# A change to a kernel

A Trainium2 kernel in raw Bass. Each change is traced through the code before it is run; then its result is given, and at the end why.

## The inputs

From the reference program:

~~~python
D_MODEL = 1024
BATCH = 1
SEQ = 512
DEPTH = 2
CHUNK = 64
RMS_EPS = 1e-6
DN_WIDTH = D_MODEL // 2
DN_DHEAD = 128
DN_HEADS = DN_WIDTH // DN_DHEAD
DN_CONV = 4
SA_WIDTH = D_MODEL // 4
SA_DHEAD = 64
SA_HEADS = SA_WIDTH // SA_DHEAD
SA_DKV = SA_DHEAD
IDX_HEADS = 4
IDX_DHEAD = 64
IDX_TOPK_MAX = 256
Q_BLOCK = 128
HG_WIDTH = D_MODEL // 4
HG_DHEAD = 64
HG_HEADS = HG_WIDTH // HG_DHEAD
D_MIX = DN_WIDTH + SA_WIDTH + HG_WIDTH
D_FF = 2816
FFN_CONV = 3
SPLIT_SIZES = (DN_WIDTH, DN_WIDTH, DN_WIDTH, DN_WIDTH, DN_HEADS, DN_HEADS,
               SA_WIDTH, SA_DKV, SA_DKV, IDX_HEADS * IDX_DHEAD, IDX_DHEAD, IDX_HEADS,
               HG_WIDTH, HG_WIDTH, HG_WIDTH, HG_WIDTH)
D_IN = sum(SPLIT_SIZES)
SPLIT_POINTS = tuple(int(p) for p in np.cumsum(SPLIT_SIZES)[:-1])
HEAD_DIM = 64
LRU_WIDTH = D_MODEL // 2
LRU_BLOCKS = LRU_WIDTH // HEAD_DIM
SB_HEADS = D_MODEL // 256
FOX_HEADS = D_MODEL // 256
SB_WIDTH = SB_HEADS * HEAD_DIM
CONV_WIDTH = 4
LRU_C = 8.0
def setup_inputs(seed=0):
    out = dict(first_inputs(seed))
    for name, value in second_inputs(seed + 1).items():
        if name != "x":
            out[name + "_2"] = value
    return out
def setup_inputs(seed=0):
    import zlib
    import numpy as np
    out = dict(_drawn_inputs(seed))
    spreads = {}
    factors = {'hg_lb': 7.337,
     'hg_norm': 2.996,
     'b_fgate_2': 34.216,
     'conv_b_2': 2.889,
     'b_rgate_2': 57.214,
     'b_igate_2': 32.888,
     'g_qk_2': 3.513}
    for name, (base, spread) in spreads.items():
        noise = np.random.default_rng([zlib.crc32(name.encode()), seed]).standard_normal(out[name].shape)
        drawn = base * np.exp(spread * noise) if base else spread * noise
        out[name] = __import__('jax').numpy.asarray(drawn.astype(out[name].dtype))
    for name, factor in factors.items():
        out[name] = (out[name] * factor).astype(out[name].dtype)
    return out
~~~

## The kernel

This version passes the check below. Parts that the changes do not touch are left out, as marked.

~~~python
from contextlib import ExitStack, contextmanager
import concourse.bass as bass
from concourse import mybir
F32 = mybir.dt.float32
F32R = mybir.dt.float32r
I32 = mybir.dt.int32
ALU = mybir.AluOpType
ACT = mybir.ActivationFunctionType
AX = mybir.AxisListType.X
P = 128
T = 512
NT = T // P
# ... lines 13 to 15 left out
C = 64
NC = T // C
# ... lines 18 to 33 left out
HGQ, HGF, HGI, HGG = 2764, 3020, 3276, 3532
# ... lines 35 to 49 left out
HEADS = range(4)
# ... lines 51 to 74 left out
B_TAP, B_DNC, B_DNN, B_HGN, B_LB = 0, 2 * NF, 2 * NF + 48, 2 * NF + 49, 2 * NF + 50
# ... lines 76 to 79 left out
        self.sem = ctx.enter_context(nc.semaphore(name))
# ... lines 81 to 84 left out
    def next(self, eng, n=1):
        at = self.seen.setdefault(id(eng), [0, 0])
        at[1] += n
        eng.wait_ge(self.sem, at[0] + at[1])
# ... lines 89 to 114 left out
def program(nc, a, out):
    ctx = ExitStack()
    with ctx:
        def sb(name, *shape, dt=F32):
            return ctx.enter_context(nc.sbuf_tensor(name, list(shape), dt))
        def ev(name):
            return Event(nc, ctx, name)
        ps = ctx.enter_context(nc.psum_tensor("ps", [P, 8, 512], F32))
# ... lines 123 to 128 left out
        std = sb("std", P, T)
        rstd = sb("rstd", P, T)
        ident = sb("ident", P, P)
# ... lines 132 to 143 left out
        epsc = sb("epsc", P, 1)
# ... lines 145 to 187 left out
        dnT = take(12, T)
        zT = take(4, T)
# ... lines 190 to 195 left out
        hgq = take(2, T)
        hgf = take(2, T)
        hgg = take(2, T)
        hgi = take(NT, 256)
        ol = [rounded("ol1", at[0], 8, T)]
        oT = take(8, T)
        at_bet = at[0]
        bet = take(T)
# ... lines 204 to 227 left out
        gtmp = saqi[:, 0, :]
# ... lines 229 to 238 left out
        qe = [take(T // 2) for m in range(2)]
# ... lines 240 to 243 left out
        hqd, hkd, kdT = wide(kb, 0), wide(kb, 1), wide(kd, 0)
        hgl = sav[:, 0, 0:2 * NC].rearrange("p (q c) -> p q c", q=2)
        hS = arena[:, at_bet:at_bet + 2 * T].rearrange("p (c q d) -> p c q d", c=NC, q=2)
        ho = dnT[:, 9:11, :]
        yT = dnT[:, 0:8, :]
        hk = [saq[:, q, :] for q in range(2)]
        hb = [saqi[:, q, :] for q in range(2)]
        hs = [hgf[:, q, :] for q in range(2)]
        he = [sak, saki]
# ... lines 253 to 267 stand in the diff
        sbq = take(2, T)
        sbk = take(4, T)
# ... lines 270 to 272 left out
        ol.append(rounded("ol2", at[0], 8, T))
# ... lines 274 to 325 left out
        dve_order = ev("dve_order")
        act_order = ev("act_order")
# ... lines 328 to 330 left out
        mm_free = ev("mm_free")
        bc_done = ev("bc_done")
        bc_used = ev("bc_used")
        sq_ready = ev("sq_ready")
        sq_used = ev("sq_used")
        std_done = ev("std_done")
        rec_done = ev("rec_done")
# ... lines 338 to 355 left out
        ix_used = ev("ix_used")
# ... lines 357 to 364 left out
        g_in = ev("g_in")
        g_abs = ev("g_abs")
        g_soft = ev("g_soft")
# ... lines 368 to 383 left out
        hg_eb = ev("hg_eb")
        hg_qd = ev("hg_qd")
        hg_b = ev("hg_b")
        hg_sub = ev("hg_sub")
        hg_exp = ev("hg_exp")
        hg_qk = ev("hg_qk")
        hg_gram = ev("hg_gram")
        hg_pred = ev("hg_pred")
        ah_clear = ev("ah_clear")
        dn_a = ev("dn_a")
        o_more = ev("o_more")
        hg_dec = ev("hg_dec")
        hg_edec = ev("hg_edec")
        hg_kd = ev("hg_kd")
        hg_turn = ev("hg_turn")
        hg_turned = ev("hg_turned")
        hg_ds = ev("hg_ds")
        hg_s = ev("hg_s")
        hg_o = ev("hg_o")
        hg_oc = ev("hg_oc")
        mix_ready = ev("mix_ready")
        o_set = ev("o_set")
        o_hi = ev("o_hi")
        o_lo = ev("o_lo")
# ... lines 408 to 438 left out
        small2_copied = ev("small2_copied")
        small_loaded = ev("small_loaded")
        in_mixers = [bc_done, bc_used, ix_go, s_raw, s_turn, small_hi, small_lo, small_done, v_raw, v_turn, v_copied,
                     conv_done, conv_tap, silu_done, ix_done, ix_relu, ix_used, lg_done, lg_max, at_exp,
                     at_norm, at_turn, at_copied, at_pv, at_out, g_in, g_abs, g_soft, g_cum, g_turn, g_cols,
                     g_ecol, dn_q, dn_p, dn_v, dn_exp, dn_r, rc_ws, rc_u, rc_o, rc_ds, rc_s, rc_oc, hg_ke,
                     hg_eb, hg_qd, o_set, o_hi, o_lo, hg_b, hg_sub, hg_exp, hg_qk, hg_gram, hg_pred, ah_clear, dn_a, o_more, hg_dec, hg_edec,
                     hg_kd, hg_turn, hg_turned, hg_ds, hg_s, hg_o, hg_oc, mix_ready, fx_raw, g_gelu, lr_gates,
                     lr_sig, lr_tanh, lr_y, lr_u, lr_rec, lr_root, nr_used, o2_early, sb_abs, sb_e1, sb_z,
                     sb_sp, sb_l, sb_p, sb_min, sb_exp, sb_w, sb_pv, sb_out, sb_used, ff_in, ff_ln, ff_sel,
                     pad_ready, small2_copied]
        x_in = a["x"]
# ... lines 451 to 464 left out
        def _(sp):
# ... lines 466 to 468 left out
            def slot(halves, i=None):
# ... lines 470 to 475 left out
                for dst, src in halves(p):
                    sp.dma_start(dst, src).then_inc(w_loaded[p].sem, 16)
# ... lines 478 to 508 left out
            def rows(dst, src, part):
                sp.dma_start(dst, src).then_inc(p_loaded[part].sem, 16)
# ... lines 511 to 541 left out
            for l in range(DEPTH):
# ... lines 543 to 552 left out
                    for o in range(DEPTH):
                        rows_2(o, 2)
                slot(lambda p: [(wring[:, p, 0, :, :], w[:, :, SAK:SAK + P])])
# ... lines 556 to 562 stand in the diff
                    slot(cols(wo, c, c + P))
                ffn(at_layer(up1, l), dn1[bass.ds(l, 1)].rearrange("l f d -> (l f) d"))
            for l in range(DEPTH):
# ... lines 566 to 584 left out
        def _(g):
# ... lines 586 to 641 left out
            for l in range(DEPTH):
                for n in range(POOL_SPLITS):
                    p, h = (11 + n // 2) % 2, n % 2
                    if n == POOL_SPLITS - 2:
# ... lines 646 to 650 left out
                        for m in range(BY_POOL, HG_ITEMS):
                            L = LEVELS[m // 2]
# ... lines 653 to 702 left out
        def _(s):
            link = Order(s, act_order)
            n_sq = [0]
            n_norm = [0]
# ... lines 707 to 714 left out
            def split(i=None, whole=False, first=None):
                p, half = place[1] % 2, place[2]
                if half == 0:
                    turn = place[0] + place[1] // 2
                    s.wait_ge(w_loaded[p].sem, (turn + 1 if i is None else turn + i + 1) * 48)
                mm_done.ring(s, 2)
                if first:
                    first()
                s.activation(wh[:, n_split[0] % 2, :, :], wring[:, p, half, :, :], ACT.Copy).then_inc(w_hi.sem, 1)
                n_split[0] += 1
                place[1] += 1 if half or whole else 0
                place[2] = 0 if half or whole else 1
# ... lines 727 to 786 left out
            def softmax(lgb, prb, mxb, smb, pTb, beside=None):
                def exp(i):
# ... lines 789 to 792 left out
                    s.activation(prb[:, i % 4, 0:K], lgb[:, i % 4, 0:K], ACT.Exp, scale=-1.0,
                                 bias=mxb[:, i % 4:i % 4 + 1], accum_out=smb[:, i % 4, 0:1])\
# ... lines 795 to 857 left out
            for l in range(DEPTH):
# ... lines 859 to 875 left out
                def relu(i):
                    ix_done.next(s)
                    if i and i % 4 == 0:
                        ix_used.next(s)
                    K = (i // 4 + 2) * P
                    s.activation(rl[:, i % 4, 0:K], ps[:, 4 + i % 4, 0:K], ACT.Relu).then_inc(ix_relu.sem, 1)
                def tap(j):
                    if j >= 2:
                        s.wait_ge(silu_done.sem, j - 1)
                    s.activation(cbuf[:, j % 2, :], ps[:, j % 4, :], ACT.Copy,
                                 scale=par[:, 1, B_DNC + 36 + j:B_DNC + 37 + j]).then_inc(conv_tap.sem, 1)
# ... lines 887 to 896 stand in the diff
                    split(first=lambda: tap(j) if j < 12 else keep(j))
                    if 1 <= j < 12:
# ... lines 899 to 902 left out
                    if 8 <= j < 16:
                        square(dnT[:, j - 8, :])
                    if j == 13 and not l:
# ... lines 906 to 934 stand in the diff
                        s.activation(hs[q], hs[q], ACT.Ln, scale=lb[:, 1, q:q + 1], bias=lb[:, 2, q:q + 1])\
                            .then_inc(hg_b.sem, 1)
                softmax(lg, pr, mx, sm, pT, rates)
                for q in range(2):
                    s.activation(hk[q], hk_in[q], ACT.Copy, scale=lb[:, 1, q:q + 1]).then_inc(act_order.sem, 1)
                act_order.next(s, 2)
                g_cols.next(s)
                s.activation(egcol[:, :, :], gcol[:, :, 0:4], ACT.Exp).then_inc(g_ecol.sem, 1)
                def decay(m):
                    if m >= HG_ITEMS:
                        return
                    hg_sub.next(s)
# ... lines 947 to 961 stand in the diff
                for h in HEADS:
                    s.wait_ge(dn_v.sem, dn_count("C", h))
                    s.activation(eg[:, h % 2, :], ps[:, dn_bank("G", h), :], ACT.Exp).then_inc(dn_exp.sem, 1)
                    s.activation(decc[h % 2], decc[h % 2], ACT.Exp).then_inc(dn_exp.sem, 1)
                    if h < 2:
                        decay(h)
                for j in range(5):
                    parted(j)
                    decay(j + 2)
                def uw(h, *keys):
                    for key in keys:
                        s.wait_ge(dn_p.sem, dn_count(*key))
                        src = ps[:, dn_bank(*key), :]
                        if key[0] == "U":
                            dst = dnT[:, 8 + key[1], :]
                        else:
                            dst = dnT[:, 4 + 2 * key[1]:6 + 2 * key[1], :]\
                                .rearrange("p h (n e c) -> p h n e c", n=NT, e=2)[:, :, :, key[2], :]
                            src = src.rearrange("p (h n c) -> p h n c", h=2, n=NT)
                        s.activation(dst, src, ACT.Copy).then_inc(dn_a.sem, 1)
                parted(5)
# ... lines 983 to 985 left out
                        decay(7)
                for c in range(NC):
# ... lines 988 to 1005 stand in the diff
                    s.wait_ge(rec_done.sem, n_norm[0])
                    n_norm[0] += 1
                    s.activation(std[0:N, 0:cols], ps[0:N, 7, 0:cols], ACT.Sqrt, bias=epsc[0:N, 0:1], scale=1.0 / n)\
# ... lines 1009 to 1027 stand in the diff
                    o_set.next(s)
                    high_part(oT, k)
                deviation(P, 16, C)
                for k in (6, 7):
                    o_set.next(s)
                    high_part(oT, k)
                def y_square(k):
                    split()
# ... lines 1036 to 1045 left out
            for l in range(DEPTH):
# ... lines 1047 to 1056 left out
                def down_square(d):
                    if d == 1:
                        link(s.activation(hgw[:, 0:4], par[:, 1, B2_LAM:B2_LAM + 4], ACT.Abs))
                        s.activation(hgw[:, 4:8], hgw[:, 0:4], ACT.Exp, scale=-1.0).then_inc(g_abs.sem, 1)
# ... lines 1061 to 1069 left out
                s.activation(wsh[:, :, :], wsm[:, :, :], ACT.Copy).then_inc(small_hi.sem, 1)
                s.preload_act_table_set("natural_log_exp_and_others")
                def gate(j):
                    lr_gates.next(s)
                    s.activation(lr_t[j], ps[:, 5, :], ACT.Sigmoid, bias=par[:, 1, B2_BR + j:B2_BR + j + 1])\
                        .then_inc(act_order.sem, 1)
# ... lines 1076 to 1079 left out
                    s.activation(lr_t[j], lr_t[j], ACT.Tanh, scale=hgw[:, 12 + j:13 + j]).then_inc(lr_tanh.sem, 1)
                for n in range(3, 21):
# ... lines 1082 to 1084 left out
                    if n == 4:
# ... lines 1086 to 1088 left out
                        s.activation(ftmp[0:4, :], ftmp[0:4, :], ACT.Ln, bias=1.0).then_inc(ff_ln.sem, 1)
# ... lines 1090 to 1096 left out
                    if n == 17:
                        for j in range(4):
                            lr_rec.next(s)
                            s.activation(lr_t[j], lr_t[j], ACT.Sqrt).then_inc(lr_root.sem, 1)
# ... lines 1101 to 1176 left out
        def _(pe):
# ... lines 1178 to 1180 left out
            n_sq = [0]
            n_norm = [0]
# ... lines 1183 to 1236 left out
            def first_out(lo, half, ks, begin=False):
                if begin:
                    first[half] = parts_ready(True), bank()
                w, b = first[half]
                for k in ks:
                    m = product(ps[:, b, :], wh[:, w, k, :], hh[:, k, :], wl[:, w, k, :], lo[:, k, :],
                                begin and k == ks[0], k == KD - 1)
                if ks[-1] == KD - 1:
                    m.then_inc(mm_done.sem, 1)
# ... lines 1246 to 1273 left out
            def stair_part(m, n):
                R = NT * n
                sq_ready.next(pe)
                if m == 0 and n_norm[0]:
                    pe.wait_ge(std_done.sem, n_norm[0])
                for t in range(NT):
                    j = NT * m + t
                    i = pe.matmul(ps[0:R, 7, 0:P], stair[:, 31 - j:31 - j + R],
                                  sq[:, n_sq[0] % 4, t * P:(t + 1) * P], start=j == 0, stop=j == R - 1)
                i.then_inc(sq_used.sem, 1)
                n_sq[0] += 1
# ... lines 1285 to 1445 left out
            for l in range(DEPTH):
# ... lines 1447 to 1496 left out
                pe.wait_ge(mm_free.sem, mm_free.seen[id(pe)][0] + mm_free.seen[id(pe)][1] + 2)
                def beside(i):
                    m = i // 2
                    if i % 2 and m < 8:
                        if m == 0:
                            pe.wait_ge(v_copied.sem, 1)
                            pe.wait_ge(rec_done.sem, n_norm[0])
                        else:
                            pe.wait_ge(bc_used.sem, m)
# ... lines 1506 to 1509 left out
                        x.then_inc(bc_done.sem, 1)
# ... lines 1511 to 1514 left out
                    if i == 17:
                        g_cum.next(pe)
                        pe.wait_ge(bc_used.sem, 8)
# ... lines 1518 to 1527 left out
                def ring(*key):
                    n = DN_AT[key]
                    if n >= DN_RING:
                        by, count = DN_DONE[DN_KEYS[n - DN_RING]]
                        pe.wait_ge(dn_a.sem if by == "ACT" else dn_v.sem, count)
# ... lines 1533 to 1561 left out
                def gates(h):
                    pe.matmul(ps[:, ring("G", h), :], hsel[:, h, :], gg[:, :], start=True, stop=True)\
                        .then_inc(dn_p.sem, 1)
# ... lines 1565 to 1578 stand in the diff
                        else:
                            n = 2 * (m % 2) + i
                            k = hk[(m - HG_ITEMS) // 2][:, n * P:(n + 1) * P]
                        g_ = pe.matmul(ps[:, b, i * w:(i + 1) * w], k, q_[:, i * w:(i + 1) * w],
                                       start=True, stop=True)
                    g_.then_inc(hg_gram.sem, 1)
                dn_q.next(pe)
                turn(ring("LA"), lambda n: level[:, 1 + n, :])
                pe.transpose(ps[:, ring("LB"), 0:P], level[:, 5, :], ident[:]).then_inc(dn_p.sem, 1)
# ... lines 1588 to 1640 left out
                pe.wait_ge(dn_a.sem, 8)
                for c in range(NC):
                    r, n, par_ = C * (c % 2), c // 2, c % 2
                    bo = 5 + c % 2
                    for g_ in range(2):
                        pe.wait_ge(rc_s.sem, 1 if c == 0 else 1 + 4 * (c - 1) + 2 * g_ + 2)
                        for h in (2 * g_, 2 * g_ + 1):
                            m = pe.matmul(ps[r:r + C, 1 + g_, (h % 2) * P:(h % 2 + 1) * P],
                                          dnT[:, 4 + h, c * C:(c + 1) * C], S[:, c % 2, h, :], start=True, stop=True)
                        m.then_inc(rc_ws.sem, 1)
                    for g_ in range(2):
                        rc_u.next(pe)
                        if c == NC - 1:
                            continue
                        for h in (2 * g_, 2 * g_ + 1):
# ... lines 1656 to 1661 stand in the diff
                        pe.matmul(ps[:, bo, h * C:(h + 1) * C], S[:, c % 2, h, :], dnT[:, h, c * C:(c + 1) * C],
                                  start=True, stop=False)
                        m = pe.matmul(ps[:, bo, h * C:(h + 1) * C], u[:, par_, h, :], qkm[:, h, n, :],
                                      start=False, stop=True)
# ... lines 1666 to 1702 stand in the diff
                            r = 64 * (h % 2)
                            pe.matmul(ps[r:r + 64, HG_INTRA[q], n * P:(n + 1) * P], hgi[:, n, h * 64:h * 64 + 64],
                                      Ah[q][:, n, r * 2:r * 2 + P], start=True, stop=True)
                def inter(q):
                    for c in range(NC):
                        for r in (0, 64):
# ... lines 1709 to 1720 stand in the diff
                        c = 8 * q + 2 * n
                        i = pe.matmul(ps[:, 7, c:c + 2], sq[:, n_sq[0] % 4, n * P:(n + 1) * P], bdones[:, 0:P:64],
                                      start=True, stop=True)
                    i.then_inc(sq_used.sem, 1)
                    n_sq[0] += 1
                def cast(q):
                    for n in range(NT):
                        for e in range(2):
                            c = 8 * q + 2 * n + e
# ... lines 1730 to 1743 stand in the diff
                cast(1)
                pe.wait_ge(o_more.sem, 2)
                first_out(ol[0], 0, (2, 3))
                first_out(ol[0], 1, (2, 3))
                rest_out(ol[0])
# ... lines 1749 to 1752 left out
            for l in range(DEPTH):
# ... lines 1754 to 1759 left out
                def column_sums(m):
                    sq_ready.next(pe)
                    if m == 0:
                        pe.wait_ge(std_done.sem, n_norm[0])
# ... lines 1764 to 1767 left out
                    i.then_inc(sq_used.sem, 1)
# ... lines 1769 to 1814 left out
                def scores(h):
                    q = h // 2
                    if h == 0:
                        at = mm_free.seen[id(pe)]
                        pe.wait_ge(mm_free.sem, at[0] + at[1] + 4)
# ... lines 1820 to 1892 left out
        def _(v):
# ... lines 1894 to 1907 left out
            n_sq = [0]
            half = [0, 0]
            def split(whole=False):
                p, h = half
                w = n_split[0] % 2
                n_split[0] += 1
                w_hi.next(v)
                v.tensor_tensor(wl[:, w, :, :], wring[:, p, h, :, :], wh[:, w, :, :].bitcast(F32), ALU.subtract)\
                    .then_inc(w_lo.sem, 1)
                if h or whole:
                    v.drain().then_inc(w_free[p].sem, 1)
                    half[:] = [1 - p, 0]
                else:
                    half[1] = 1
# ... lines 1922 to 1930 left out
            def row_roots(n):
                std_done.next(v)
                v.reciprocal(rstd[0:NT * n, 0:P], std[0:NT * n, 0:P]).then_inc(rec_done.sem, 1)
                rec_done.next(v)
# ... lines 1935 to 2000 left out
            def softmax(lgb, prb, mxb, smb, mask, dst, beside=None):
# ... lines 2002 to 2009 left out
                def scale(i):
# ... lines 2011 to 2044 left out
            def ffn(dst, evicted, conv_first=False, ada=False, squares=True, last=False):
# ... lines 2046 to 2049 left out
                def later(i, j, h):
                    act_tap.next(v)
                    b, dst = filled(), conv[:, h, j, :]
# ... lines 2053 to 2057 left out
                def parted(i, j):
                    k = bass.ds(i * (2 * T) + j * T, T)
                    link(v.tensor_copy(ah[:, k], conv[:, 0, j, :]))
                    v.tensor_tensor(al[:, k], conv[:, 0, j, :], ah[:, k].bitcast(F32), ALU.subtract)\
                        .then_inc(act_ready.sem, 1)
# ... lines 2063 to 2165 left out
            for l in range(DEPTH):
# ... lines 2167 to 2212 left out
                v.sem_inc(g_in.sem, 1)
                def choice():
                    for t in range(1, NT):
# ... lines 2216 to 2222 left out
                        v.sem_inc(ix_used.sem, 1)
# ... lines 2224 to 2237 left out
                for j in range(12):
                    conv_tap.next(v)
                    b, dst = filled(), cbuf[:, j % 2, :]
# ... lines 2241 to 2259 left out
                v.wait_ge(silu_done.sem, 13)
                def turned(b, dst):
# ... lines 2262 to 2272 stand in the diff
                        link(v.scalar_tensor_tensor(gg[0:4, :], gg[0:4, :], 0.0, gtmp[0:4, :], ALU.max, ALU.add))
                    if i == 3:
                        turned(2, hgi[:, :, P:2 * P])
# ... lines 2276 to 2281 left out
                    if i % 2 == 0 and 2 <= i < 18:
                        j = i // 2 - 1
                        bc_done.next(v)
                        v.scalar_tensor_tensor(dnT[:, j, :], dnT[:, j, :], P ** -0.5 if j < 4 else 1.0,
                                               ps[:, BESIDE, :], ALU.mult, ALU.mult).then_inc(bc_used.sem, 1)
# ... lines 2287 to 2298 left out
                def exponent(m):
                    if m >= BY_POOL:
                        return
                    L = LEVELS[m // 2]
                    src = hb[m % 2].rearrange("p (n c) -> p n c", c=2 * L)
                    if m >= 2:
                        v.wait_ge(hg_qk.sem, 2 * (m - 1))
                    v.tensor_tensor(he[m % 2].rearrange("p (n c) -> p n c", c=2 * L), src,
                                    src[:, :, L - 1:L].broadcast_to([P, T // (2 * L), 2 * L]), ALU.subtract)\
                        .then_inc(hg_sub.sem, 1)
                def scaled(m):
# ... lines 2310 to 2312 left out
                    v.tensor_tensor(qe[q].rearrange("p (n c) -> p n c", c=L), cut(hgq[:, q, :], L)[:, :, 1, :],
                                    e4[:, :, 1, :], ALU.mult).then_inc(hg_qk.sem, 1)
                    v.tensor_tensor(cut(kk[q], L)[:, :, 0, :], cut(hk[q], L)[:, :, 0, :],
                                    e4[:, :, 0, :], ALU.mult).then_inc(hg_qk.sem, 1)
                def selected(m):
                    v.wait_ge(hg_gram.sem, m + 1)
                    if m >= 2:
                        v.wait_ge(hg_pred.sem, m - 1)
                    if m < HG_ITEMS:
                        i, q = m // 2, m % 2
                        L, src = LEVELS[i], ps[:, GRAM[q], :]
                        dst = Ah[q].rearrange("p n (h b o c) -> p (n h) b o c", h=2, o=2, c=L)
                        mask = level[:, i, :].rearrange("p (b o c) -> p b o c", o=2, c=L)[:, None, :, 1, :]
                        v.copy_predicated(dst[:, :, :, 1, :], mask.bitcast(I32).broadcast_to([P, 8, 64 // L, L]),
# ... lines 2327 to 2333 stand in the diff
                exponent(0)
                exponent(1)
# ... lines 2336 to 2390 left out
                for i in range(1, 6):
# ... lines 2392 to 2406 left out
                    if i == 1:
                        v.wait_ge(ah_clear.sem, 3)
# ... lines 2409 to 2426 left out
                v.wait_ge(dn_a.sem, 8)
# ... lines 2428 to 2430 left out
                for c in range(NC):
# ... lines 2432 to 2438 left out
                    if c == NC - 1:
                        continue
                    if c < NC - 2:
                        scaled(6 + c)
                    for g_ in range(2):
                        rc_ds.next(v)
                        for h in (2 * g_, 2 * g_ + 1):
                            v.scalar_tensor_tensor(S[:, 1 - c % 2, h, :], S[:, c % 2, h, :], egl[:, h, c:c + 1],
# ... lines 2447 to 2468 stand in the diff
                        at_ = ((c - 1) // 2) * P + q * 64
                        i = v.scalar_tensor_tensor(hS[:, c, q, :], hS[:, c - 1, q, :], hgl[:, q, c - 1:c],
                                                   ps[:, STATES[(c - 1) % 2], at_:at_ + 64], ALU.mult, ALU.add)
                    if c < NC - 1:
# ... lines 2473 to 2478 stand in the diff
                                           ps[:, FACTORS[h], :], ALU.mult, ALU.mult).then_inc(bc_used.sem, 1)
                    v.wait_ge(bc_used.sem, 9 + h)
# ... lines 2481 to 2493 stand in the diff
                    v.wait_ge(o_hi.sem, k + 3)
                    v.tensor_tensor(ol[0][:, k, :], oT[:, k, :], hh[:, k, :].bitcast(F32), ALU.subtract)\
                        .then_inc(o_more.sem, 1)
                std_done.next(v)
                v.reciprocal(rstd[:, 0:16], std[:, 0:16]).then_inc(rec_done.sem, 1)
                rec_done.next(v)
                hg_oc.next(v, 2)
                for q in range(2):
# ... lines 2502 to 2504 left out
                    v.tensor_tensor(oT[:, 6 + q, :], ho[:, q, :], hgg[:, q, :], ALU.mult).then_inc(o_set.sem, 1)
# ... lines 2506 to 2525 left out
            for l in range(DEPTH):
# ... lines 2527 to 2612 left out
                def fx_norm(m):
                    dst, src = fxq if m < 2 else fxk, fxraw[:, m, :]
# ... lines 2615 to 2789 left out
~~~

## The check

Each version is built for the chip and then run in the instruction-level simulator with its race detector on. The run must end, and the outputs must be finite and agree with the reference within bounds. A version can fail by a data race, a semaphore race, a deadlock, NaN or inf, wrong values, a read of memory that it has not written, or a refusal by the build. The simulator fills memory that was never written with NaN and refuses most reads of bytes that still belong to an earlier tile.

## Change 1, to the kernel above

~~~diff
--- before.py
+++ after.py
@@ -253,15 +253,14 @@
         hk_in = [oT[:, 6 + q, :] for q in range(2)]
         qm = [oT[:, m, :] for m in range(2)]
         kk = [oT[:, 2 + m, :] for m in range(2)]
-        qm_last = [dnT[:, 4 + m, :] for m in range(4)]
         HG_ITEMS = 2 * len(LEVELS)
         GRAM = (0, 7)
-        GRAM_LAST = (2, 3)
-        FACTORS = (4, 7, 0, 1)
-        STATES = (5, 6)
-        HG_INTRA = (4, 7)
-        HG_INTER = (2, 3)
-        HG_FACTOR = (5, 6)
+        TURNS = (3, 4)
+        FACTORS = (0, 7, 5, 6)
+        STATES = (3, 4)
+        HG_INTRA = (1, 2)
+        HG_INTER = (3, 4)
+        HG_FACTOR = (3, 4)
         at[0] = 0
         uT = take(4, T)
         gT = take(4, T)
@@ -556,7 +555,7 @@
                 slot(cols(w, SAQ, SAQ + P))
                 for c in range(DNQ, DNBA, 2 * P):
                     slot(cols(w, c, c + P))
-                for c in (HGQ, HGF, HGG, HGI):
+                for c in (HGQ, HGG, HGF, HGI):
                     slot(cols(w, c, c + P))
                 wo = at_layer(wo1, l)
                 for c in range(0, D, 2 * P):
@@ -887,10 +886,16 @@
                 def silu(j):
                     conv_done.next(s)
                     s.activation(dnT[:, j, :], cbuf[:, j % 2, :], ACT.Silu).then_inc(silu_done.sem, 1)
-                kept = [zT[:, j, :] for j in range(4)] + [x[:, j, :] for x in (hgq, hgf, hgg) for j in range(2)]
+                kept = [zT[:, j, :] for j in range(4)] + [x[:, j, :] for x in (hgq, hgg) for j in range(2)]
                 def keep(j):
-                    s.activation(kept[j - 12], ps[:, j % 4, :], ACT.Copy if j in (18, 19) else ACT.Silu)\
-                        .then_inc(mm_free.sem, 1)
+                    if j < 20:
+                        s.activation(kept[j - 12], ps[:, j % 4, :], ACT.Silu).then_inc(mm_free.sem, 1)
+                    else:
+                        if j == 20:
+                            s.wait_ge(ix_used.sem, 3)
+                        s.activation(hk_in[j - 20], ps[:, j % 4, :], ACT.Sigmoid, scale=-1.0)
+                        s.activation(hs[j - 20], ps[:, j % 4, :], ACT.Sigmoid)
+                        s.drain().then_inc(mm_free.sem, 1)
                 for j in range(22):
                     if j == 12:
                         silu(11)
@@ -906,29 +911,23 @@
                         s.wait_ge(pt_copied.sem, 3)
                         s.activation(cact[:, :], cs[:, :], ACT.Silu).then_inc(c_act.sem, 1)
                 s.drain().then_inc(silu_done.sem, 1)
+                g_in.next(s)
+                s.activation(bet[0:4, :], bet[0:4, :], ACT.Sigmoid).then_inc(act_order.sem, 1)
+                act_order.next(s)
+                s.wait_ge(sq_used.sem, n_sq[0])
+                s.activation(std[0:32, 0:P], ps[0:32, 7, 0:P], ACT.Sqrt, bias=epsc[0:32, 0:1])\
+                    .then_inc(std_done.sem, 1)
+                n_norm[0] += 1
+                s.preload_act_table_set("natural_log_exp_and_others")
                 raw(cbuf[:, 0, :], 2, 1)
-                g_in.next(s)
                 link(s.activation(head[:, 3:4], head[:, 0:1], ACT.Exp))
                 if not l:
                     s.wait_ge(pt_copied.sem, 4)
                     s.activation(hgw[:, 8:12], hgw[:, 4:8], ACT.Exp).then_inc(c_act.sem, 1)
                 link(s.activation(gtmp[0:4, :], gg[0:4, :], ACT.Abs))
                 link(s.activation(gtmp[0:4, :], gtmp[0:4, :], ACT.Exp, scale=-1.0))
-                link(s.activation(gtmp[0:4, :], gtmp[0:4, :], ACT.Ln, bias=1.0))
-                s.activation(bet[0:4, :], bet[0:4, :], ACT.Sigmoid).then_inc(g_soft.sem, 1)
-                s.wait_ge(ix_used.sem, 3)
-                for q in range(2):
-                    s.activation(hk_in[q], hgf[:, q, :], ACT.Sigmoid, scale=-1.0).then_inc(act_order.sem, 1)
-                act_order.next(s, 2)
-                for q in range(2):
-                    s.activation(hs[q], hgf[:, q, :], ACT.Sigmoid).then_inc(act_order.sem, 1)
-                act_order.next(s, 2)
-                s.wait_ge(sq_used.sem, n_sq[0])
-                s.activation(std[0:32, 0:P], ps[0:32, 7, 0:P], ACT.Sqrt, bias=epsc[0:32, 0:1])\
-                    .then_inc(std_done.sem, 1)
-                n_norm[0] += 1
+                s.activation(gtmp[0:4, :], gtmp[0:4, :], ACT.Ln, bias=1.0).then_inc(g_soft.sem, 1)
                 raw(cbuf[:, 1, :], 3, 0)
-                s.preload_act_table_set("natural_log_exp_and_others")
                 def rates(i):
                     if 10 <= i < 12:
                         q = i - 10
@@ -947,15 +946,15 @@
                     link(s.activation(he[m % 2], he[m % 2], ACT.Abs))
                     s.activation(he[m % 2], he[m % 2], ACT.Exp, scale=-1.0).then_inc(hg_exp.sem, 1)
                 def parted(m):
+                    if m >= 2:
+                        s.wait_ge(hg_gram.sem, m - 1)
                     if m < HG_ITEMS:
-                        if m >= 2:
-                            s.wait_ge(hg_gram.sem, m - 1)
                         hg_qk.next(s, 2)
-                        c, src, dst = 64, qe[m % 2], qm[m % 2]
+                        c, src = 64, qe[m % 2]
                     else:
                         q, half = (m - HG_ITEMS) // 2, m % 2
-                        c, src, dst = P, hgq[:, q, half * T // 2:(half + 1) * T // 2], qm_last[m - HG_ITEMS]
-                    dst = dst.rearrange("p (n h c) -> p n h c", h=2, c=c)
+                        c, src = P, hgq[:, q, half * T // 2:(half + 1) * T // 2]
+                    dst = qm[m % 2].rearrange("p (n h c) -> p n h c", h=2, c=c)
                     for h in range(2):
                         s.activation(dst[:, :, h, :], src.rearrange("p (n c) -> p n c", c=c), ACT.Copy,
                                      scale=bdones[:, 64 * h:64 * h + 1]).then_inc(hg_ke.sem, 1)
@@ -988,18 +987,29 @@
                     if c < NC - 2:
                         parted(6 + c)
                         decay(8 + c)
-                    if c == NC - 2:
+                    if c == 4:
                         for q in range(2):
                             s.activation(hqd[:, q, :], hb[q], ACT.Exp).then_inc(hg_eb.sem, 1)
+                    if c == 5:
+                        parted(12)
+                    if c == 6:
+                        parted(13)
+                        for q in range(2):
+                            hg_dec.next(s)
+                            s.activation(hkd[:, q, :], hkd[:, q, :], ACT.Exp).then_inc(hg_edec.sem, 1)
+                    if c == 7:
+                        parted(14)
+                        parted(15)
+                        for q in range(2):
+                            hg_turn.next(s)
+                            s.activation(kdT[:, q, :], ps[:, TURNS[q], :], ACT.Copy).then_inc(hg_turned.sem, 1)
                     rc_o.next(s)
                     s.activation(oraw[:, :, c * C:(c + 1) * C],
                                  ps[:, 5 + c % 2, 0:256].rearrange("p (h c) -> p h c", h=4),
                                  ACT.Copy).then_inc(rc_oc.sem, 1)
-                    if c == NC - 2:
-                        for q in range(2):
-                            hg_dec.next(s)
-                            s.activation(hkd[:, q, :], hkd[:, q, :], ACT.Exp).then_inc(hg_edec.sem, 1)
+                    if c == 6:
                         s.preload_act_table_set("sqrt_and_others")
+                        split()
                 rc_oc.next(s, NC)
                 def deviation(N, cols, n):
                     s.wait_ge(sq_used.sem, n_sq[0])
@@ -1009,19 +1019,17 @@
                         .then_inc(std_done.sem, 1)
                 for h in HEADS:
                     square(oraw[:, h, :])
-                for q in range(2):
-                    hg_turn.next(s)
-                    s.activation(kdT[:, q, :], ps[:, q, :], ACT.Copy).then_inc(hg_turned.sem, 1)
-                deviation(4 * NT, P, P)
-                for m in range(4):
-                    parted(HG_ITEMS + m)
-                split()
                 split()
                 s.wait_ge(at_out.sem, 16)
                 for k in (4, 5):
                     high_part(oT, k)
+                deviation(4 * NT, P, P)
+                for q in range(2):
+                    hg_o.next(s)
+                    s.activation(ho[:, q, :], ps[:, HG_INTER[q], :], ACT.Copy).then_inc(hg_oc.sem, 1)
                 for k in range(4):
                     if k == 2:
+                        hg_oc.next(s, 2)
                         for q in range(2):
                             hg_oc.next(s)
                             square(ho[:, q, :])
@@ -1565,14 +1573,9 @@
                     spread(ring("C", h), h, gg[:, :])
                 def gram(m):
                     hg_ke.next(pe, 2)
-                    if m < HG_ITEMS:
-                        if m >= 2:
-                            pe.wait_ge(hg_pred.sem, m - 1)
-                        b, w, q_ = GRAM[m % 2], P, qm[m % 2]
-                    else:
-                        if m >= HG_ITEMS + 2:
-                            pe.wait_ge(hg_pred.sem, m - 1)
-                        b, w, q_ = GRAM_LAST[m % 2], 2 * P, qm_last[m - HG_ITEMS]
+                    if m >= 2:
+                        pe.wait_ge(hg_pred.sem, m - 1)
+                    b, w, q_ = GRAM[m % 2], P if m < HG_ITEMS else 2 * P, qm[m % 2]
                     for i in range(T // w):
                         if m < HG_ITEMS:
                             k = kk[m % 2][:, i * P:(i + 1) * P]
@@ -1656,6 +1659,13 @@
                             m = pe.matmul(ps[:, 3 + g_, (h % 2) * P:(h % 2 + 1) * P], kd[:, h, n, :], u[:, par_, h, :],
                                           start=True, stop=True)
                         m.then_inc(rc_ds.sem, 1)
+                    if c == NC - 1:
+                        for q in range(2):
+                            hg_kd.next(pe)
+                            for n_ in range(NT):
+                                i = pe.transpose(ps[:, TURNS[q], n_ * P:(n_ + 1) * P],
+                                                 hkd[:, q, n_ * P:(n_ + 1) * P], ident[:])
+                            i.then_inc(hg_turn.sem, 1)
                     if c >= 2:
                         pe.wait_ge(rc_oc.sem, c - 1)
                     for h in range(4):
@@ -1666,37 +1676,10 @@
                     m.then_inc(rc_o.sem, 1)
                     if c < NC - 2:
                         gram(6 + c)
-                for q in range(2):
-                    hg_kd.next(pe)
-                    for n in range(NT):
-                        i = pe.transpose(ps[:, q, n * P:(n + 1) * P], hkd[:, q, n * P:(n + 1) * P], ident[:])
-                    i.then_inc(hg_turn.sem, 1)
-                pe.wait_ge(hg_pred.sem, HG_ITEMS)
-                for h in HEADS:
-                    stair_part(h, 4)
-                n_norm[0] += 1
-                hg_turned.next(pe, 2)
-                for c in range(NC):
-                    n, r = c // 2, 64 * (c % 2)
-                    for h in range(4):
-                        ro, q = 64 * (h % 2), h // 2
-                        i = pe.matmul(ps[ro:ro + 64, STATES[c % 2], n * P + q * 64:n * P + q * 64 + 64],
-                                      kdT[r:r + 64, q, n * P + ro:n * P + ro + 64],
-                                      hgi[r:r + 64, n, h * 64:h * 64 + 64], start=True, stop=True)
-                i.then_inc(hg_ds.sem, 1)
-                gram(HG_ITEMS)
-                gram(HG_ITEMS + 1)
-                pe.wait_ge(rec_done.sem, n_norm[0])
-                for h in HEADS:
-                    for t in range(NT):
-                        j = NT * h + t
-                        i = pe.matmul(ps[:, FACTORS[h], t * P:(t + 1) * P], ident[:, j:j + 1].broadcast_to([P, P]),
-                                      rstd[:, 0:P], start=True, stop=True)
-                    i.then_inc(bc_done.sem, 1)
-                gram(HG_ITEMS + 2)
-                gram(HG_ITEMS + 3)
+                    else:
+                        gram(2 * c)
+                        gram(2 * c + 1)
                 def intra(q):
-                    pe.wait_ge(bc_used.sem, 9 + q)
                     pe.wait_ge(hg_pred.sem, HG_ITEMS + 2 * q + 2)
                     for n in range(NT):
                         for h in (2 * q, 2 * q + 1):
@@ -1709,12 +1692,31 @@
                             i = pe.matmul(ps[r:r + 64, HG_INTER[q], c * C:(c + 1) * C], hS[r:r + 64, c, q, :],
                                           hqd[r:r + 64, q, c * C:(c + 1) * C], start=True, stop=True)
                     i.then_inc(hg_o.sem, 1)
+                hg_turned.next(pe, 2)
+                for c in range(NC):
+                    n, r = c // 2, 64 * (c % 2)
+                    for h in range(4):
+                        ro, q = 64 * (h % 2), h // 2
+                        i = pe.matmul(ps[ro:ro + 64, STATES[c % 2], n * P + q * 64:n * P + q * 64 + 64],
+                                      kdT[r:r + 64, q, n * P + ro:n * P + ro + 64],
+                                      hgi[r:r + 64, n, h * 64:h * 64 + 64], start=True, stop=True)
+                i.then_inc(hg_ds.sem, 1)
                 intra(0)
                 intra(1)
+                for h in HEADS:
+                    stair_part(h, 4)
+                n_norm[0] += 1
                 hg_s.next(pe)
                 hg_qd.next(pe, 2)
                 inter(0)
                 inter(1)
+                pe.wait_ge(rec_done.sem, n_norm[0])
+                for h in HEADS:
+                    for t in range(NT):
+                        j = NT * h + t
+                        i = pe.matmul(ps[:, FACTORS[h], t * P:(t + 1) * P], ident[:, j:j + 1].broadcast_to([P, P]),
+                                      rstd[:, 0:P], start=True, stop=True)
+                    i.then_inc(bc_done.sem, 1)
                 def sums(q):
                     sq_ready.next(pe)
                     for n in range(NT):
@@ -1730,14 +1732,15 @@
                             i = pe.matmul(ps[64 * e:64 * e + 64, HG_FACTOR[q], n * P:(n + 1) * P],
                                           rstd[:, c:c + 1].broadcast_to([P, 64]), ident[:], start=True, stop=True)
                     i.then_inc(bc_done.sem, 1)
-                pe.wait_ge(bc_used.sem, 12)
+                pe.wait_ge(bc_used.sem, 9)
                 pe.wait_ge(o_lo.sem, 2)
                 first_out(ol[0], 0, (4, 5), True)
+                pe.wait_ge(o_lo.sem, 4)
+                first_out(ol[0], 0, (0, 1))
+                pe.wait_ge(bc_used.sem, 10)
                 sums(0)
                 sums(1)
                 n_norm[0] += 1
-                pe.wait_ge(o_lo.sem, 4)
-                first_out(ol[0], 0, (0, 1))
                 first_out(ol[0], 1, (4, 5, 0, 1), True)
                 pe.wait_ge(rec_done.sem, n_norm[0])
                 cast(0)
@@ -2262,11 +2265,10 @@
                     v_turn.next(v)
                     v.tensor_copy(dst, ps[:, b, :].rearrange("p (n c) -> p n c", n=NT)).then_inc(v_copied.sem, 1)
                 pick(4)
+                row_roots(8)
                 pick(4)
                 turned(BESIDE, hgi[:, :, 0:P])
                 def beside(i):
-                    if i == 0:
-                        row_roots(8)
                     if i == 1:
                         g_soft.next(v)
                         link(v.tensor_scalar(head[:, 3:4], head[:, 3:4], -1.0, None, ALU.mult))
@@ -2327,7 +2329,7 @@
                                           src.rearrange("p (a b c) -> p a b c", a=8, c=L)).then_inc(hg_pred.sem, 1)
                     else:
                         q, half = (m - HG_ITEMS) // 2, m % 2
-                        src = ps[:, GRAM_LAST[half], :]
+                        src = ps[:, GRAM[half], :]
                         v.copy_predicated(Ah[q][:, 2 * half:2 * half + 2, :].rearrange("p n (h c) -> p (n h) c", h=2),
                                           ident[:, None, :].bitcast(I32).broadcast_to([P, NT, P]),
                                           src.rearrange("p (a b) -> p a b", a=NT)).then_inc(hg_pred.sem, 1)
@@ -2447,22 +2449,24 @@
                                                    ps[:, 3 + g_, (h % 2) * P:(h % 2 + 1) * P],
                                                    ALU.mult, ALU.add).then_inc(rc_s.sem, 1)
                     selected(5 + c)
-                    if c == NC - 2:
+                    if c == 5:
                         for q in range(2):
                             v.tensor_tensor(hkd[:, q, :].rearrange("p (n c) -> p n c", c=C),
                                             chunk_end(hb[q]).broadcast_to([P, NC, C]),
                                             hb[q].rearrange("p (n c) -> p n c", c=C), ALU.subtract)\
                                 .then_inc(hg_dec.sem, 1)
-                for q in range(2):
-                    hg_edec.next(v)
-                    v.tensor_tensor(hkd[:, q, :], hk[q], hkd[:, q, :], ALU.mult).then_inc(hg_kd.sem, 1)
+                    if c == 6:
+                        for q in range(2):
+                            hg_edec.next(v)
+                            v.tensor_tensor(hkd[:, q, :], hk[q], hkd[:, q, :], ALU.mult).then_inc(hg_kd.sem, 1)
+                selected(HG_ITEMS)
+                selected(HG_ITEMS + 1)
                 for q in range(2):
                     hg_eb.next(v)
                     link(v.tensor_copy(hgl[:, q, :, None], chunk_end(hqd[:, q, :])))
                     v.tensor_tensor(hqd[:, q, :], hgq[:, q, :], hqd[:, q, :], ALU.mult).then_inc(hg_qd.sem, 1)
-                row_roots(4)
-                selected(HG_ITEMS)
-                selected(HG_ITEMS + 1)
+                selected(HG_ITEMS + 2)
+                selected(HG_ITEMS + 3)
                 hg_ds.next(v)
                 for c in range(1, NC):
                     for q in range(2):
@@ -2473,6 +2477,7 @@
                         link(i)
                     else:
                         i.then_inc(hg_s.sem, 1)
+                row_roots(4)
                 def normed(h):
                     bc_done.next(v)
                     v.scalar_tensor_tensor(oraw[:, h, :], oraw[:, h, :], par[:, 1, B_DNN:B_DNN + 1],
@@ -2481,13 +2486,10 @@
                     v.tensor_tensor(oT[:, h, :], oraw[:, h, :], zT[:, h, :], ALU.mult).then_inc(o_set.sem, 1)
                 normed(0)
                 normed(1)
-                selected(HG_ITEMS + 2)
-                selected(HG_ITEMS + 3)
                 for q in range(2):
-                    hg_o.next(v)
-                    v.tensor_copy(ho[:, q, :], ps[:, HG_INTER[q], :]).then_inc(dve_order.sem, 1)
-                    dve_order.next(v)
+                    v.wait_ge(hg_oc.sem, q + 1)
                     v.tensor_tensor(ho[:, q, :], ho[:, q, :], ps[:, HG_INTRA[q], :], ALU.add).then_inc(hg_oc.sem, 1)
+                hg_oc.next(v, 2)
                 normed(2)
                 normed(3)
                 for k in (2, 3):
~~~

### Trace

1. Hunks in order.
 - Bank constants: `qm_last` and `GRAM_LAST` go. `TURNS`, `STATES`, `HG_INTER` and `HG_FACTOR` become banks 3, 4; `FACTORS` is 0, 7, 5, 6; `HG_INTRA` is 1, 2.
 - Weight order: HGG comes before HGF.
 - `keep`: j=20, 21 write `hk_in` (oT rows 6, 7) and `hs` from PSUM, behind `ix_used` 3.
 - Sigmoid of `bet`, the norm Sqrt and the table preload move earlier.
 - `parted`: all 16 items use `qm[m % 2]`.
 - ScalarE chunk loop: the `hg_eb` exponents at c=4, parted(12..15), `hg_edec`, `hg_turned`, one `split()`.
 - ScalarE tail: ScalarE copies `ho` from `HG_INTER` and increments `hg_oc`; it takes `hg_oc.next(s, 2)` before the squares.
 - PE: uniform gram, transposes at c=7, grams 12..15, reordered tail, `bc_used` waits 9 and 10.
 - VectorE: `row_roots`, `selected`, `hg_dec` and `hg_kd` move; the add into `ho` waits on `hg_oc` q+1.

2. Column order. HGQ fills j=16, 17; HGG now fills 18, 19; HGF fills 20, 21. `kept` is z (4), hgq (2), hgg (2), so `kept[j - 12]` ends at index 7 for j=19. j=20, 21 index `hk_in[0..1]` and `hs[0..1]`. `hs` is hgf, formerly the raw copy. The sigmoids read `ps[:, j % 4, :]`, and the `drain` carries `mm_free`, so both reads are finished before the bank is freed. The data agree with the old result.

3. Can `s.wait_ge(ix_used.sem, 3)` at j=20 stall? VectorE increments `ix_used` in `choice`, three times for t=1..3. VectorE also has `v.wait_ge(silu_done.sem, 13)`, which the drain after j=21 satisfies. If the third increment came only after that wait, the engines would block. The lines that advance `choice` inside the 12-tap loop are left out, so this stays undecided.

4. Chunk-loop gram counts. PE issues gram(6+c) for c=0..5, so gram(11) comes at c=5. It issues gram(12), gram(13) at c=6 and gram(14), gram(15) at c=7.
 - parted(12) needs `hg_gram` 11, which is gram(10), c=4.
 - parted(13) at c=6 needs 12, which is gram(11), c=5.
 - parted(14) at c=7 needs 13 and parted(15) needs 14, which are gram(12) and gram(13) of c=6.
 - gram(12) needs `hg_pred` 11, selected(10) at VectorE c=5; gram(13) needs 12, selected(11) at c=6.
 - gram(14) and gram(15) need 13 and 14, given by selected(12) and selected(13) directly after VectorE's loop.
 No cycle closes here. Reuse of `qm` is safe, since each parted waits for the gram two back.

5. Transposes into banks 3 and 4 at c=7. The last `rc_ds` products there are from c=6. VectorE reads them in its c=6 updates, before the products that increment `hg_kd`. PE waits `hg_kd.next(pe)`. That wait depends on `hg_edec`, which ScalarE performs at c=6 after `hg_dec` from VectorE c=5. VectorE is strict FIFO with non-overlapping starts by the Trainium skill's Vector page, and `rc_s` is waited as well at PE's c=7 `ws` products: for g_=1 the value is 1+24+2+2 = 29. That covers all 28 updates plus the first increment, so the reads are finished.

6. ScalarE at c=7 waits `hg_turn` before `rc_o`. PE issues the transposes before the bank 5/6 output products. PE's own `rc_oc` wait is c-1 = 6, given by ScalarE c=0..5. This also closes.

7. State products. `hg_turned.next(pe, 2)` shows that both transpose banks were read before `STATES` (3, 4) are written. `hg_s` follows the last VectorE combination, which reads them; only then does `inter` write 3 and 4. intra(0) waits `hg_pred` 12+2 = 14 and writes bank 1; intra(1) waits 16 and writes bank 2. The last u products were read before `rc_u`, two of which PE waits at c=7.

8. Bank 7: gram(15) was read once `hg_pred` is 16, waited by intra(1), before `stair_part`. ScalarE reads bank 7 for the deviation, `row_roots(4)` follows, then PE waits `rec_done` and writes `FACTORS[1]` = 7. Bank 0 is released by the same `hg_pred`. Banks 5 and 6 were copied to `oraw` before the squares. `sums` overwrites 7 after `bc_used` 10, which is normed(1). `cast` writes 3 and 4 only after the `ho` squares, hence after the ScalarE copies. The banks that `rest_out` takes are in left-out lines.

9. The new `ho` handshake. Who can raise `hg_oc`? ScalarE runs:
 `hg_o.next(s)`, then `s.activation(ho[:, q, :], ps[:, HG_INTER[q], :], ACT.Copy).then_inc(hg_oc.sem, 1)` for q=0, 1.
 VectorE runs:
 `v.wait_ge(hg_oc.sem, q + 1)`, then `v.tensor_tensor(ho[:, q, :], ho[:, q, :], ps[:, HG_INTRA[q], :], ALU.add).then_inc(hg_oc.sem, 1)`.
 Both engines increment one counter. Take the layer's count as 0.
 - q=0: VectorE waits for 1. VectorE's own increment follows this wait, so only copy 0 can supply it. This wait is sound.
 - q=1: VectorE waits for 2. Copy 0 gives 1. The value 2 can come from copy 1, or from VectorE's own add 0.

10. Does anything else force copy 1 before add 1? Copy 1 waits for the second `hg_o`, from inter(1), issued after inter(0). If that copy is still running when add 0 finishes, the counter is 2 from copy 0 and add 0, and add 1 may start. It then reads and writes `ho[:, 1, :]` (dnT row 10), which copy 1 is writing. Between the two adds there is no `hg_o` wait on VectorE and no other ScalarE signal. The old code used `hg_o.next(v)` and a separate `dve_order` on one engine, so it had no such mixture.

11. Do the later waits repair it? `hg_oc.next(v, 2)` stands after both adds and asks only for 2, so it comes too late. ScalarE's `hg_oc.next(s, 2)` is also met by copy 0, add 0 or copy 1 in mixed order. The final value 4 needs all four increments and is sound. ScalarE's value 3 is reached after its own two copies are issued; the third increment could be either add 0 or, given the early start, both adds with one copy. It inherits the same ambiguity.

12. Remaining places. `std_done`/`rec_done`: the first norm is one Sqrt and `row_roots(8)`, in matching order on both engines. `row_roots(4)` now follows the state scan, while ScalarE's deviation waits `sq_used` from the stair products, which PE issues after `hg_ds`. VectorE's scan needs only `hg_ds`, so there is no cycle. Activation tables: the Sqrt comes before the `natural_log_exp_and_others` preload and the later one after `sqrt_and_others`, which is consistent.

13. Weighing. The firm fault is in step 9: the wait for `hg_oc` ≥ 2 can be met by different increments, from two engines with no order between copy 1 and add 0. Its consequence is an unordered access to `ho[:, 1, :]`, but the counter itself is ambiguous and its wait stands before add 1, so the semaphore finding likely comes first. The stall of step 3 would precede it but rests on unprinted lines. The forecast is a semaphore race, with a data race on `ho` as the nearest alternative.

Verdict before the run: it fails with a semaphore race (chance of passing: 6 in 100).

### Result

The version failed with a semaphore race.

~~~text
SemaphoreRace: DVE (I-20057) waits for semaphore $212 hg_oc >= 2, which can be met by Activation (I-3214) (incremented it to 2) and also by DVE (I-20055) (incremented it to 3): on hardware the wait may pass after either.
~~~

## Trying a fix

Step 9 found this fault: DVE's wait for `hg_oc` >= 2 is met by Activation's copy 1 (to 2) or by DVE's own add, I-20055 (to 3). Both copies must be counted before either add; `hg_oc.next(v, 2)` moved ahead of the loop supplies that.

~~~diff
--- before.py
+++ after.py
@@ -2487,8 +2487,7 @@
                 normed(0)
                 normed(1)
+                hg_oc.next(v, 2)
                 for q in range(2):
-                    v.wait_ge(hg_oc.sem, q + 1)
                     v.tensor_tensor(ho[:, q, :], ho[:, q, :], ps[:, HG_INTRA[q], :], ALU.add).then_inc(hg_oc.sem, 1)
-                hg_oc.next(v, 2)
                 normed(2)
                 normed(3)
~~~

Only the two copies can now raise `hg_oc` to 2, and both adds follow that wait. ScalarE's waits for 2, 3 and 4 and VectorE's later wait for 4 then have one order of increments. Copy 1 needs only `inter(1)`, not an add, so no cycle appears. The remaining risk is a second fault in left-out lines, such as the banks that `rest_out` takes; a pass is the likelier outcome. Chance of passing: 77 in 100.

The patched version passed the check.

The run confirms that this order cures the race and shows no second fault in the simulator; the patched version was not run on a chip. "Both copies must be counted before either add" holds for one shared counter with ScalarE's `hg_oc.next(s, 2)` kept: add 0 itself needs copy 0, so its possible overlap with copy 1 is given up. "Copy 1 needs only `inter(1)`" is too narrow: `deviation(4 * NT, P, P)` also stands before it on ScalarE.

## Why change 1 failed

For a wait for at least a count, an increment that it does not count is safe when it is ordered after the wait, or after the increments that the wait counted. Add 0 was ordered after neither the second wait nor copy 1. Before the change one engine, VectorE, did both copy and add, with `hg_o.next(v)` before each copy and `dve_order` between copy and add, so `hg_oc` counted adds alone.

On a chip the early pass would let add 1 touch `ho[:, 1, :]` while copy 1 may still be writing it. Both factor rounds behind `normed(0)` and `normed(1)` follow `inter(1)` on PE, so copy 1's input is ready by then, but none of them waits for copy 1. Wrong values are therefore possible; how likely they are was not run.

The trace in hindsight. The trace's forecast was right. Step 9 decided it, and step 10 showed that nothing else orders copy 1 before add 1.

Step 5 is false where it cites "strict FIFO with non-overlapping starts by the Trainium skill's Vector page": that page says a next op that is not held starts earlier. Its conclusion survives on the recounted wait, 1 + 4·6 + 2 + 2 = 29, which covers all 28 updates.

Step 3 rested on the left-out lines that advance `choice`. The patched version keeps `s.wait_ge(ix_used.sem, 3)` at that place and ran to the end, so in the simulator that doubt is settled. The step 8 doubt about `rest_out` banks drew no complaint there either.

To carry over. When more than one place increments a semaphore, as after work moves to another engine, list for each wait value every increment that could supply it. If one that the wait does not count is ordered neither after the wait nor after the counted increments, as add 0 here, the value does not prove that the counted accesses have finished.
